# A change to a kernel

A Trainium2 kernel in Tile. Each change is traced through the code before it is run; then its result is given, and at the end why.

## The inputs

From the reference program:

~~~python
D_MODEL = 1024
BATCH = 1
SEQ = 2048
DEPTH = 2
GRID_W = 64
CTX_LEN = 256
N_MIXERS = 2
N_RWKV = (DEPTH + N_MIXERS - 1) // N_MIXERS
N_MLA = DEPTH // N_MIXERS
NORM_EPS = 1e-6
RWKV_HEAD = 64
RWKV_HEADS = D_MODEL // RWKV_HEAD
DECAY_LORA = 64
ICLR_LORA = 64
GN_EPS = 64e-5
N_DIR = 2
MLA_HEADS = 16
QK_NOPE = 64
QK_ROPE = 32
V_HEAD = 64
Q_LORA = 384
KV_LORA = 256
MLA_GATE = MLA_HEADS * V_HEAD
MLA_IN = Q_LORA + KV_LORA + QK_ROPE + MLA_GATE
ROPE_THETA = 10000.0
Q_BLOCK = 128
kernel_name = 'hybrid_rwkv7_mla_dit_prefix'
_drawn_inputs = setup_inputs
def setup_inputs(seed: int = 0) -> dict:
    key = jax.random.key(seed)
    ks = iter(jax.random.split(key, 40))
    nrm = lambda shape, scale: scale * jax.random.normal(next(ks), shape, jnp.float32)
    D, NR, NM = D_MODEL, N_RWKV, N_MLA
    return {
        'x': nrm((BATCH, SEQ, D), 1.0),
        'c': nrm((BATCH, D), 1.0),
        'ctx': nrm((BATCH, CTX_LEN, D), 1.0),
        'c_ctx': nrm((D,), 1.0),
        'norm_g': 1.0 + nrm((DEPTH, D), 0.05),
        'mod_w': nrm((DEPTH, D, 3 * D), 0.5 * D ** -0.5),
        'mod_b': nrm((DEPTH, 3 * D), 0.05),
        'rwkv_mu': jax.random.uniform(next(ks), (NR, 6, D), jnp.float32),
        'rwkv_w_in': nrm((NR, 4, D, D), D ** -0.5),
        'rwkv_w0': jax.random.uniform(next(ks), (NR, N_DIR, D), jnp.float32, -6.0, -1.0),
        'rwkv_w1': nrm((NR, N_DIR, D, DECAY_LORA), D ** -0.5),
        'rwkv_w2': nrm((NR, N_DIR, DECAY_LORA, D), 0.5 * DECAY_LORA ** -0.5),
        'rwkv_a0': nrm((NR, N_DIR, D), 0.1),
        'rwkv_a1': nrm((NR, N_DIR, D, ICLR_LORA), D ** -0.5),
        'rwkv_a2': nrm((NR, N_DIR, ICLR_LORA, D), 0.5 * ICLR_LORA ** -0.5),
        'rwkv_k_k': 0.85 + nrm((NR, D), 0.05),
        'rwkv_k_a': 1.0 + nrm((NR, D), 0.05),
        'rwkv_r_k': nrm((NR, RWKV_HEADS, RWKV_HEAD), 0.1),
        'rwkv_lnx_g': 1.0 + nrm((NR, D), 0.05),
        'rwkv_lnx_b': nrm((NR, D), 0.02),
        'rwkv_w_out': nrm((NR, D, D), D ** -0.5),
        'mla_w_in': nrm((NM, D, MLA_IN), D ** -0.5),
        'mla_q_norm_g': 1.0 + nrm((NM, Q_LORA), 0.05),
        'mla_w_qb': nrm((NM, Q_LORA, MLA_HEADS * (QK_NOPE + QK_ROPE)), Q_LORA ** -0.5),
        'mla_kv_norm_g': 1.0 + nrm((NM, KV_LORA), 0.05),
        'mla_w_kvb': nrm((NM, KV_LORA, MLA_HEADS * (QK_NOPE + V_HEAD)), KV_LORA ** -0.5),
        'mla_w_out': nrm((NM, MLA_GATE, D), MLA_GATE ** -0.5),
        'final_g': 1.0 + nrm((D,), 0.05),
    }
def setup_inputs(seed=0):
    import zlib
    import numpy as np
    out = dict(_drawn_inputs(seed))
    spreads = {}
    factors = {'ctx': 3.32,
     'c_ctx': 4.531,
     'norm_g': 3.912,
     'rwkv_w1': 8.0,
     'rwkv_w2': 8.0,
     'rwkv_a0': 8.0,
     'rwkv_k_k': 3.102,
     'rwkv_k_a': 3.37,
     'rwkv_lnx_g': 8.0,
     'rwkv_lnx_b': 8.0,
     'mla_q_norm_g': 8.0,
     'mla_w_qb': 4.229,
     'mla_kv_norm_g': 8.0}
    for name, (base, spread) in spreads.items():
        noise = np.random.default_rng([zlib.crc32(name.encode()), seed]).standard_normal(out[name].shape)
        drawn = base * np.exp(spread * noise) if base else spread * noise
        out[name] = __import__('jax').numpy.asarray(drawn.astype(out[name].dtype))
    for name, factor in factors.items():
        out[name] = (out[name] * factor).astype(out[name].dtype)
    return out
~~~

## The kernel

This version passes the check below. Parts that the changes do not touch are left out, as marked.

~~~python
import math
from contextlib import ExitStack
import numpy as np
import concourse.bass as bass
import concourse.bacc as _bacc
import concourse.tile as _tile
from concourse import mybir
from concourse.bass_utils import run_bass_kernel_spmd
F32 = mybir.dt.float32
F32R = mybir.dt.float32r
AF = mybir.ActivationFunctionType
ALU = mybir.AluOpType
PSUM = bass.MemoryType.PSUM
DRAM = bass.MemoryType.DRAM
P = 128
D = 1024
KT = 8
NCTX = 256
SEQ = 2048
T = NCTX + SEQ
NH = 16
HD = 64
C = 32
NCH = T // C
SB = 128
NSB = T // SB
CPS = SB // C
KAPPA = math.exp(-0.5)
BLOCKS = [(0, NCTX)] + [(NCTX + 512 * i, 512) for i in range(4)]
QL = 384
KVL = 256
QKD = 96
# ... lines 33 to 38 stand in the diff
    "mod_w": (2, D, 3 * D), "mod_b": (2, 3 * D), "rwkv_mu": (1, 6, D), "rwkv_w_in": (1, 4, D, D),
    "rwkv_w0": (1, 2, D), "rwkv_w1": (1, 2, D, 64), "rwkv_w2": (1, 2, 64, D), "rwkv_a0": (1, 2, D),
    "rwkv_a1": (1, 2, D, 64), "rwkv_a2": (1, 2, 64, D), "rwkv_k_k": (1, D), "rwkv_k_a": (1, D),
    "rwkv_r_k": (1, 16, 64), "rwkv_lnx_g": (1, D), "rwkv_lnx_b": (1, D), "rwkv_w_out": (1, D, D),
    "mla_w_in": (1, D, 1696), "mla_q_norm_g": (1, QL), "mla_w_qb": (1, QL, 1536),
    "mla_kv_norm_g": (1, KVL), "mla_w_kvb": (1, KVL, 2048), "mla_w_out": (1, D, D), "final_g": (D,),
}
def _consts():
    p = np.arange(128)
    ident = np.eye(128, dtype=np.float32)
    ind = np.zeros((128, 8, 32), np.float32)
    indt = np.zeros((128, 8, 128), np.float32)
    for f in range(8):
        ind[p, f, 2 * (f // 4) + p // 64] = 1.0
        indt[32 * (f % 4) + 2 * (f // 4) + p // 64, f, p] = 1.0
    smask = np.broadcast_to((np.arange(512) % C != 0).astype(np.float32), (128, 512))
    s = ((p % 64) % 32)[:, None]
    t = np.arange(32)[None, :]
    isk = (p % 64 < 32)[:, None]
    masks = []
    for d in range(2):
        ts, tr = (t, t) if d == 0 else (31 - t, 31 - t)
        sk = s if d == 0 else 31 - s
        ak = np.where(isk, (sk < t).astype(np.float32), 0.0)
        ar = np.where(isk, sk <= tr, s <= tr).astype(np.float32)
        masks.append(np.concatenate([ak, ar], 1).astype(np.float32))
    eye2 = (p[:, None] % 64 == np.arange(64)[None, :]).astype(np.float32)
    ones = np.ones((128, 128), np.float32)
    parts = {"ident": ident, "ind": ind.reshape(128, 256), "indt": indt.reshape(128, 1024), "smask": smask,
             "amask": np.concatenate(masks, 1), "eye2": eye2, "ones": ones}
    off, cols = {}, []
    n = 0
    for k, v in parts.items():
        off[k] = (n, v.shape[1])
        n += v.shape[1]
        cols.append(v.astype(np.float32))
    return np.ascontiguousarray(np.concatenate(cols, 1)), off
def _rope_tables():
    row = np.repeat(np.arange(SEQ // GRID_W), GRID_W).astype(np.float32)
    col = np.tile(np.arange(GRID_W), SEQ // GRID_W).astype(np.float32)
    inv = (1.0 / (np.float32(10000.0) ** (np.arange(0, 16, 2, dtype=np.float32) / np.float32(16)))).astype(np.float32)
    ang = np.concatenate([row[:, None] * inv, col[:, None] * inv], -1).astype(np.float32)
    cos, sin = np.cos(ang).astype(np.float32), np.sin(ang).astype(np.float32)
    ct = np.concatenate([cos, cos], 1).T
    st = np.concatenate([-sin, sin], 1).T
    return np.ascontiguousarray(np.concatenate([ct, st], 0))
_CONST, _COFF = _consts()
_ROPE = _rope_tables()
def rev(ap, n):
    return bass.AP(ap.tensor, ap.offset + n - 1, [ap.ap[0], [-1, n]])
def revlast(ap):
    step, n = ap.ap[-1]
    return bass.AP(ap.tensor, ap.offset + step * (n - 1), [list(x) for x in ap.ap[:-1]] + [[-step, n]])
def chunked(ap):
    return ap.rearrange("p (c t) -> p c t", t=C)
class Build:
    def __init__(self, nc, tc, ins, out):
        self.nc, self.tc, self.ins, self.out = nc, tc, ins, out
        self.dbg = {}
        self.gcol = {}
    def run(self, upto=99):
        nc, tc = self.nc, self.tc
        with ExitStack() as es:
            self.dp = es.enter_context(tc.tile_pool(name="dram", bufs=1, space=DRAM))
            self.cp = es.enter_context(tc.tile_pool(name="persist", bufs=1))
            self.scratch()
            self.params()
            if upto >= 1:
                self.mod(0)
                self.hidden()
            if upto >= 2:
                with ExitStack() as sv:
                    self.solve_pool(sv)
                    self.project()
                    if upto >= 3:
                        self.scan()
            if upto >= 5:
                self.mla_project()
            if upto >= 6:
                self.attention()
# ... lines 119 to 126 left out
    def scratch(self):
# ... lines 128 to 139 left out
        self.h2T = self.scr("h2T", [KT, P, T])
# ... lines 141 to 198 left out
    def mod_gen(self, l, sp, pp):
# ... lines 200 to 206 left out
        for kt in range(KT):
# ... lines 208 to 213 left out
            yield 5
# ... lines 215 to 259 left out
    def hidden(self):
        nc, ins = self.nc, self.ins
        with self.tc.tile_pool(name="hid_sb", bufs=2) as sp, self.tc.tile_pool(name="hid_ps", bufs=4, space=PSUM) as pp:
            for t0, W in BLOCKS:
                nt = W // P
                src = ins["ctx"][0] if t0 == 0 else ins["x"][0, t0 - NCTX:t0 - NCTX + W, :]
                vi = 1 if t0 == 0 else 0
# ... lines 267 to 285 left out
                nc.sync.dma_start(self.hT[:, :, t0:t0 + W].rearrange("k p t -> p k t"), ht[:, :, :W])
    def project(self):
# ... lines 288 to 291 left out
        with ExitStack() as es:
            bp = es.enter_context(tc.tile_pool(name="pr_big", bufs=1))
# ... lines 294 to 303 left out
            for t0, W in BLOCKS:
                self.project_block(t0, W, bp, wp, tp, pp, ind, indt, smask, w2d)
                if t0 == 0:
# ... lines 307 to 348 left out
    def project_block(self, t0, W, bp, wp, tp, pp, ind, indt, smask, w2d):
        nc, ins, col = self.nc, self.ins, self.col
        lo_edge, hi_edge = t0 in (0, NCTX), t0 + W in (NCTX, T)
        nch = W // C
        c0 = t0 // C
        hb = bp.tile([P, KT, 514], F32, name="hb")
        a, b = (1 if lo_edge else 0), (W + 1 if hi_edge else W + 2)
        nc.sync.dma_start(hb[:, :, a:b], self.hT[:, :, t0 - 1 + a:t0 - 1 + b].rearrange("k p t -> p k t"))
# ... lines 357 to 496 left out
        nc.sync.dma_start(self.bon[:, t0:t0 + W], bo[:, :W])
        lh, ll = lerp_split(2)
        for f in range(KT):
# ... lines 500 to 504 left out
            nc.sync.dma_start(self.vT[f, :, t0:t0 + W], vt[:, :W])
# ... lines 506 to 510 left out
            for e in range(2):
                nc.sync.dma_start(self.vtok[t0:t0 + W, e, f, :].rearrange("(n p) d -> p n d", p=P), vk[:, :W // P, e * 64:(e + 1) * 64])
        for k in range(KT):
            L = lerp(3, k)
            nc.sync.dma_start(self.L3[k, :, t0:t0 + W], L[:, :W])
    def wstream(self, fb, srcs, depth):
        it = iter(srcs)
        q = []
        for _ in range(depth):
            src = next(it, None)
            if src is not None:
                q.append(self.filler_w(fb, src))
        while q:
            yield q.pop(0)
            src = next(it, None)
# ... lines 526 to 537 left out
    def gate_filler(self, fb, pp):
# ... lines 539 to 541 left out
        for t0 in blocks:
            W = min(GB, T - t0)
            lh = fb.tile([P, KT, GB], F32R, name="f_h")
            ll = fb.tile([P, KT, GB], F32R, name="f_l")
            for k in range(KT):
                L = fb.tile([P, GB], F32, name="f_a", bufs=3)
                nc.sync.dma_start(L[:, :W], self.L3[k, :, t0:t0 + W])
                self.split(lh[:, k, :W], ll[:, k, :W], L[:, :W], nc.vector if k % 2 else nc.gpsimd)
            yield 2
            for f in range(KT):
                hi, lo = next(ws)
# ... lines 553 to 557 left out
                nc.sync.dma_start(self.G2[f, :, t0:t0 + W], th)
                yield W / 100
    def presplit_wout(self, fb):
        nc, ins = self.nc, self.ins
        self.wod = self.scrr("wod", [KT, P, 2, KT * P])
        for f in range(KT):
# ... lines 564 to 566 left out
            yield 5
    def wo_stream(self, fb, fs, depth):
# ... lines 569 to 571 left out
        for j in range(len(fs) + depth):
# ... lines 573 to 576 left out
            if j >= depth:
                w = q.pop(0)
                yield w[:, 0], w[:, 1]
    def ro_load(self, fb, b):
        nc = self.nc
        st = {"t0": b * FB}
# ... lines 583 to 601 left out
        nc.scalar.activation(vv, vv, AF.Sqrt, scale=1.0 / HD, bias=self.r_eps)
        nc.vector.reciprocal(vv, vv)
        st["yn"] = []
        for i in range(2):
            y, y1 = ys[i]
            vb = v[:, i, :].rearrange("p (c q) -> p c q", c=4).unsqueeze(3).to_broadcast([P, 4, 4, HD])
            nc.vector.tensor_tensor(y1.rearrange("p a b d -> p (a b d)").rearrange("p (q c d) -> p c q d", q=4, c=4), y, vb, ALU.mult)
            st["yn"].append(y1.rearrange("p a b d -> p (a b d)"))
        bo = fb.tile([P, FB], F32, name="r_sq")
        nc.sync.dma_start(bo, self.bon[:, b * FB:(b + 1) * FB])
        st["bh"] = fb.tile([P, FB], F32R, name="r_bh")
        st["bl"] = fb.tile([P, FB], F32R, name="r_bl")
        self.split(st["bh"], st["bl"], bo)
        return st
    def ro_feat(self, fb, pp, st):
        nc, col = self.nc, self.col
        t0, yn = st["t0"], st["yn"]
        oh = st["oh"] = fb.tile([P, KT, FB], F32R, name="f_h")
        ol = st["ol"] = fb.tile([P, KT, FB], F32R, name="f_l")
        for f in range(KT):
            vt = fb.tile([P, FB], F32, name="r_vt", bufs=3)
            nc.sync.dma_start(vt, self.vT[f, :, t0:t0 + FB])
            g = fb.tile([P, FB], F32, name="r_g", bufs=2)
            nc.sync.dma_start(g, self.G2[f, :, t0:t0 + FB])
            pt = pp.tile([P, 2, FB], F32, name="ps_g")
            for i in range(2):
                nc.tensor.matmul(pt[:, 0, i * P:(i + 1) * P], yn[i][:, f * P:(f + 1) * P], self.ident, is_transpose=True)
            nc.tensor.matmul(pt[:, 1, :], self.r_indt[:, f, :], st["bh"], start=True, stop=False)
            nc.tensor.matmul(pt[:, 1, :], self.r_indt[:, f, :], st["bl"], start=False, stop=True)
            nc.vector.tensor_tensor(vt, vt, pt[:, 1, :], ALU.mult)
            nc.vector.scalar_tensor_tensor(vt, pt[:, 0, :], col["lg"][:, f:f + 1], vt, ALU.mult, ALU.add)
            nc.vector.scalar_tensor_tensor(vt, vt, col["lb"][:, f:f + 1], g, ALU.add, ALU.mult)
            self.split(oh[:, f, :], ol[:, f, :], vt, nc.gpsimd)
            yield 1.0
    def ro_out(self, fb, pp, st, ws):
        nc, ins = self.nc, self.ins
        t0 = st["t0"]
        ctxb = t0 < NCTX
        vi = st["vi"] = 1 if ctxb else 0
        src = ins["ctx"][0] if ctxb else ins["x"][0, t0 - NCTX:t0 - NCTX + FB, :]
        xt = []
        for i in range(2):
            xi = fb.tile([P, D], F32, name="r_x", bufs=2)
            nc.sync.dma_start(xi, src[i * P:(i + 1) * P, :])
            xt.append(xi)
        x1 = st["x1"] = fb.tile([P, KT, FB], F32, name="r_x1")
        acc = st["acc"] = fb.tile([P, FB], F32, name="r_acc")
        yield 0
        for f in range(KT):
            hi, lo = next(ws)
            ps = pp.tile([P, 2, FB], F32, name="ps_g")
            for i in range(2):
                nc.tensor.matmul(ps[:, 1, i * P:(i + 1) * P], xt[i][:, f * P:(f + 1) * P], self.ident, is_transpose=True)
            self.mm3(ps[:, 0, :], hi, lo, st["oh"], st["ol"], FB)
            nc.scalar.copy(x1[:, f, :], ps[:, 1, :])
            nc.vector.scalar_tensor_tensor(x1[:, f, :], ps[:, 0, :], self.gcol[0][:, f, vi:vi + 1], x1[:, f, :], ALU.mult, ALU.add)
            if f == 0:
                nc.scalar.activation(acc, x1[:, f, :], AF.Square)
            else:
                sq = fb.tile([P, FB], F32, name="r_sq")
                nc.scalar.activation(sq, x1[:, f, :], AF.Square)
                nc.gpsimd.tensor_tensor(acc, acc, sq, ALU.add)
            yield 2.6
        if not ctxb:
            nc.sync.dma_start(self.x1T[:, :, t0 - NCTX:t0 - NCTX + FB].rearrange("k p t -> p k t"), x1)
    def ro_norm(self, fb, pp, st):
        nc = self.nc
        t0, vi, x1 = st["t0"], st["vi"], st["x1"]
        sst = pp.tile([P, 2, FB], F32, name="ps_g")
        for i in range(2):
            nc.tensor.matmul(sst[:, 0, i:i + 1], st["acc"][:, i * P:(i + 1) * P], self.ones_c[:, 0:1], start=True, stop=True)
        r = self.rstd(fb, sst[:, 0, 0:2], 2, 1.0 / D, 1e-6)
        dg = []
        for i in range(2):
            dg.append(fb.tile([P, P], F32, name=f"r_dg{i}"))
            nc.gpsimd.tensor_scalar(dg[i], self.ident, r[:, i:i + 1], None, ALU.mult)
        yield 0.2
        pr = pp.tile([P, 2, FB], F32, name="ps_g")
        for i in range(2):
            nc.tensor.matmul(pr[:, 0, i * P:(i + 1) * P], self.ones_c, dg[i], start=True, stop=True)
# ... lines 682 to 691 stand in the diff
        ws = self.wo_stream(fb, [f for _ in order for f in range(KT)], 2)
# ... lines 693 to 712 stand in the diff
        yield from prev
    @staticmethod
    def natb(d, n):
        return n if d == 0 else ((1 - n) if n < 2 else (19 - n))
    def solve_pool(self, es):
        self.svp = es.enter_context(self.tc.tile_pool(name="solve", bufs=1, side="right"))
        self.Nd = [self.scr(f"Nd{i}", [P, 32, 32]) for i in range(2)]
        self.TT = {}
    def solve(self, n):
        nc, sp, Nd = self.nc, self.svp, self.Nd
        JS = 10
        L = sp.tile([P, 32, 32], F32, name="Lt")
        for d in range(2):
            nc.sync.dma_start(L[d * 64:(d + 1) * 64].rearrange("p s t -> p (s t)"), self.Ld[d][self.natb(d, n)])
        Na = sp.tile([P, JS, 32], F32, name="Na")
        Nb = sp.tile([P, 32 - JS, 32], F32, name="Nb")
        nc.gpsimd.memset(Na, 0.0)
        nc.gpsimd.memset(bass.AP(Na.tensor, Na.offset, [Na.ap[0], [33, JS]]), 1.0)
        nc.gpsimd.memset(Nb, 0.0)
        nc.gpsimd.memset(bass.AP(Nb.tensor, Nb.offset + JS, [Nb.ap[0], [33, 32 - JS]]), 1.0)
        for s in range(31):
            for eng, N, j0, j1 in ((nc.vector, Na, 0, min(s + 1, JS)), (nc.gpsimd, Nb, JS, s + 1)):
                k = j1 - j0
                if k <= 0:
                    continue
                w = 31 - s
                tmp = sp.tile([P, 256 if j0 == 0 else 128], F32, name="tmpa" if j0 == 0 else "tmpb")
                tv = tmp[:, :k * w].rearrange("p (j t) -> p j t", t=w)
                eng.tensor_tensor(tv, N[:, 0:k, s:s + 1].to_broadcast([P, k, w]),
                                  L[:, s, s + 1:32].unsqueeze(1).to_broadcast([P, k, w]), ALU.mult)
                eng.tensor_tensor(N[:, 0:k, s + 1:32], N[:, 0:k, s + 1:32], tv, ALU.add)
            if s % 4 == 3:
                yield
        nc.sync.dma_start(Nd[n % 2][:, 0:JS, :], Na)
        nc.sync.dma_start(Nd[n % 2][:, JS:32, :], Nb)
        if n > 0:
            self.load_tt(n)
        yield
    def load_tt(self, n):
        nc = self.nc
        tt = self.ttp.tile([P, 2, 4, 4, 32], F32, name="tt", bufs=2)
        for d in range(2):
            for cls in range(4):
                l0 = d * 64 + cls * 16
                nc.sync.dma_start(tt[32 * cls:32 * cls + 32, d].rearrange("j q g t -> j (q g) t"),
                                  self.Nd[n % 2][l0:l0 + 16].rearrange("w j t -> j w t"))
        self.TT[n] = tt
    def scan(self):
        nc, ins, tc = self.nc, self.ins, self.tc
        JS = 10
        HP_CHAIN, HP_AA = 3000, 1500
        with ExitStack() as es:
            bp = es.enter_context(tc.tile_pool(name="sc_big", bufs=1))
            sp = es.enter_context(tc.tile_pool(name="sc_sb", bufs=2))
            pp = es.enter_context(tc.tile_pool(name="sc_ps", bufs=2, space=PSUM))
            es.enter_context(tc.manual_schedule(engines={mybir.EngineType.PE}))
            amask = bp.tile([P, 2, 64], F32, name="amask")
            o, n = _COFF["amask"]
            nc.sync.dma_start(amask.rearrange("p a b -> p (a b)"), ins["consts"][:, o:o + n])
            eye2 = bp.tile([P, 64], F32, name="eye2")
            o, n = _COFF["eye2"]
            nc.sync.dma_start(eye2, ins["consts"][:, o:o + n])
            BIG = [[bp.tile([P, NH, 2, 128], F32, name=f"big{d}{i}") for i in range(2)] for d in range(2)]
            for i in range(2):
                for d in range(2):
                    for e in range(2):
                        for cc in range(2):
                            eng = nc.vector if (i + cc) % 2 else nc.gpsimd
                            eng.tensor_copy(BIG[d][i][e * 64:(e + 1) * 64, e::2, 1, cc * 64:(cc + 1) * 64],
                                            eye2[e * 64:(e + 1) * 64, :].unsqueeze(1).to_broadcast([64, 8, 64]))
            SVU = [[bp.tile([P, 2, 8, 64], F32, name=f"svu{d}{i}") for i in range(2)] for d in range(2)]
            for d in range(2):
                for i in range(2):
                    nc.gpsimd.memset(SVU[d][i], 0.0)
            KBh = {}
            def nat(d, i):
                n, cc = i // CPS, i % CPS
                return self.natb(d, n) * CPS + (cc if d == 0 else 3 - cc)
            def big(d, i):
                return BIG[d][(i // 2) % 2], (nat(d, i) % 2) * 64
# ... lines 793 to 808 left out
            def aa(i):
                for d in range(2):
# ... lines 811 to 813 left out
                    for half in range(2):
# ... lines 815 to 826 left out
                        yield
            solve, TT = self.solve, self.TT
            def step(i, aag, fillin):
# ... lines 830 to 838 left out
                    for h in range(NH):
                        r = slice(32 * (h % 4), 32 * (h % 4) + 32)
                        nc.tensor.matmul(xp[r, h // 4, :], B[:, h, 0, k:k + 32], S[:, h % 2, h // 2, :], start=True, stop=True)
                    X[d] = sp.tile([P, 4, 64], F32, name="xs")
                    nc.scalar.copy(X[d], xp)
                def u_of(d):
                    (B, k), S = BK[d], SV[d]
                    up = pp.tile([P, 4, 64], F32, name="ps_xu", bufs=2)
                    for h in range(NH):
                        cls, q = h % 4, h // 4
                        r = slice(32 * cls, 32 * cls + 32)
                        nc.tensor.matmul(up[r, q, :], tt[r, d, q, cs[d] % 4, :], X[d][r, q, :], start=True, stop=True)
                    for cls in range(4):
                        e = cls % 2
                        ur = slice(96, 128) if e == 0 else slice(32, 64)
                        dst = S[ur, e, cls // 2:8:2, :]
                        if cls < 2:
                            nc.vector.tensor_copy(dst, up[32 * cls:32 * cls + 32, :, :])
                        else:
                            nc.scalar.copy(dst, up[32 * cls:32 * cls + 32, :, :])
                def s_of(d):
                    (B, k), S, c = BK[d], SV[d], cs[d]
                    nx = SVU[d][(i + 1) % 2]
                    ps = pp.tile([P, 8, 64], F32, name="ps_s", bufs=1)
                    for h in range(NH):
                        e = h % 2
                        nc.tensor.matmul(ps[e * 64:(e + 1) * 64, h // 2, :], B[:, h, 1, k:k + 64], S[:, e, h // 2, :], start=True, stop=True)
                    for e in range(2):
                        r = slice(e * 64, (e + 1) * 64)
                        nc.vector.tensor_tensor(nx[r, e, :, :], ps[r, :, :], self.EC[d][r, :, c:c + 1].to_broadcast([64, 8, 64]), ALU.mult)
                def y_of(d):
                    (B, k), S, c = BK[d], SV[d], cs[d]
                    yp = pp.tile([P, 4, 64], F32, name="ps_xu", bufs=2)
                    for h in range(NH):
                        cls, q = h % 4, h // 4
                        nc.tensor.matmul(yp[32 * cls:32 * cls + 32, q, :], B[:, h, 0, k + 32:k + 64], S[:, h % 2, h // 2, :], start=True, stop=True)
                    ys = sp.tile([P, 4, 64], F32, name="ys")
                    nc.scalar.copy(ys, yp)
                    nc.sync.dma_start(self.yd[d][c // 8][c % 8].rearrange("k t x -> (k t) x"), ys.rearrange("p q d -> p (q d)"))
                    if i + 2 < NCH:
                        load_v(d, i + 2)
                def hp(fn, d):
                    with tc.high_priority(HP_CHAIN):
                        fn(d)
                hp(x_of, 0)
                hp(x_of, 1)
                hp(u_of, 0)
                next(aag, None)
                hp(u_of, 1)
                rate = self.fill_rate[0 if i < 47 else 1] / 3
                fillin(rate)
                if not last:
                    hp(s_of, 0)
                next(aag, None)
                hp(y_of, 0)
                fillin(rate)
                if not last:
                    hp(s_of, 1)
                next(aag, None)
                hp(y_of, 1)
                fillin(rate)
            def run_all(g):
                for _ in g:
                    pass
            def filler():
                with tc.tile_pool(name="sc_m", bufs=1, side="right") as fb:
                    yield from self.mod_gen(1, fb, pp)
                with tc.tile_pool(name="sc_f", bufs=1, side="right") as fb:
                    yield from self.gate_filler(fb, pp)
                    yield from self.presplit_wout(fb)
                with tc.tile_pool(name="sc_r", bufs=1, side="right") as fb:
                    self.ones_c = fb.tile([P, P], F32, name="ones_c")
                    nc.vector.memset(self.ones_c, 1.0)
                    self.r_eps = fb.tile([P, 1], F32, name="r_eps")
                    nc.vector.memset(self.r_eps, 64e-5)
                    self.r_indt = self.load_indt(fb, fb, "f_w", bufs=3)
                    order = ((0, 8), (4, 47), (5, 47), (3, 55), (6, 55), (2, 63), (7, 63), (1, 71), (8, 71))
                    yield from self.readout_filler(fb, pp, order)
            self.credit = 0.0
            fill = filler()
# ... lines 919 to 925 stand in the diff
                for i in range(2):
                    load_v(d, i)
            load_half(0)
            run_all(aa(0))
            run_all(aa(1))
            load_half(1)
            sol = None
            for i in range(NCH):
                n, cc = i // CPS, i % CPS
                self.now = i
                aag = aa(i + 2) if i + 2 < NCH else iter(())
                step(i, aag, fillin)
                if i % 2 == 1 and i // 2 + 2 < NCH // 2:
                    load_half(i // 2 + 2)
                if cc == 0 and n + 1 < NSB:
                    sol = solve(n + 1)
                if sol is not None:
                    for _ in range(3):
                        next(sol, None)
                    if cc == 3:
                        run_all(sol)
                        sol = None
                run_all(aag)
            self.now = 99
            run_all(fill)
    fill_rate = (5.4, 10.5)
    def load_wres(self, pool, src, kt, n, name, stage):
        nc = self.nc
        hi = pool.tile([P, kt, n], F32R, name=name + "_hi")
        lo = pool.tile([P, kt, n], F32R, name=name + "_lo")
        for k in range(kt):
            for m in range(0, n, 1024):
                w = min(1024, n - m)
                raw = stage.tile([P, 1024], F32, name="wstage")
                nc.sync.dma_start(raw[:, :w], src[k * P:(k + 1) * P, m:m + w])
                nc.scalar.copy(hi[:, k, m:m + w], raw[:, :w])
                nc.gpsimd.tensor_tensor(lo[:, k, m:m + w], raw[:, :w], hi[:, k, m:m + w].bitcast(F32), ALU.subtract)
        return hi, lo
    def gate_rows(self, pool, l, i, name):
        nc = self.nc
        g = pool.tile([P, D], F32, name=name)
        nc.sync.dma_start(g, self.gates[l][i:i + 1, :].to_broadcast([P, D]))
        nc.vector.tensor_scalar(g, g, 0.5, None, ALU.mult)
        return g
    def split(self, hi, lo, src, eng=None):
        nc = self.nc
        nc.scalar.copy(hi, src)
        (eng or nc.vector).tensor_tensor(lo, src, hi.bitcast(F32), ALU.subtract)
    def out_tile(self, pp, oh, ol, wh, wl, i, n):
        nc = self.nc
        ps = pp.tile([P, 512], F32, name="ps_o")
        for k in range(KT):
            a, b = oh[:, k, i * P:(i + 1) * P], ol[:, k, i * P:(i + 1) * P]
            x, y = wh[:, k, n * 512:(n + 1) * 512], wl[:, k, n * 512:(n + 1) * 512]
            nc.tensor.matmul(ps, a, x, start=k == 0, stop=False)
            nc.tensor.matmul(ps, a, y, start=False, stop=False)
            nc.tensor.matmul(ps, b, x, start=False, stop=k == KT - 1)
        return ps
    def mla_project(self):
        nc, ins, tc, col = self.nc, self.ins, self.tc, self.col
        self.qT = self.scr("qT", [NH, QKD, SEQ])
        self.kT = self.scr("kTd", [NH, 64, T])
        self.kpe = self.scr("kpe", [32, T])
        self.V = self.scr("V", [T, D])
        self.mG = self.scr("mG", [KT, P, SEQ])
        with ExitStack() as es:
            bp = es.enter_context(tc.tile_pool(name="ml_big", bufs=1))
            wp = es.enter_context(tc.tile_pool(name="ml_w", bufs=2))
            tp = es.enter_context(tc.tile_pool(name="ml_t", bufs=2))
            pp = es.enter_context(tc.tile_pool(name="ml_ps", bufs=3, space=PSUM))
            ones = bp.tile([P, P], F32, name="m_ones")
            o, n = _COFF["ones"]
            nc.sync.dma_start(ones, ins["consts"][:, o:o + n])
            rope = bp.tile([P, SEQ], F32, name="m_rope")
            for i in range(2):
                nc.sync.dma_start(rope[i * 64:(i + 1) * 64, :], ins["rope"])
            wqh = bp.tile([P, 3, NH, P], F32R, name="wq_hi")
            wql = bp.tile([P, 3, NH, P], F32R, name="wq_lo")
            wq = ins["mla_w_qb"][0].rearrange("(k p) (h m) -> k p h m", p=P, m=QKD)
            for k in range(3):
# ... lines 1006 to 1022 left out
            for t0, W in BLOCKS:
                ctxb = t0 == 0
                lh = bp.tile([P, KT, 512], F32R, name="hh")
                ll = bp.tile([P, KT, 512], F32R, name="hl")
                for k in range(KT):
                    hf = tp.tile([P, 512], F32, name="hf")
                    nc.sync.dma_start(hf[:, :W], self.h2T[k, :, t0:t0 + W])
# ... lines 1030 to 1068 left out
                else:
                    xs = slice(t0 - NCTX, t0 - NCTX + W)
# ... lines 1071 to 1074 left out
                nc.sync.dma_start(self.kpe[:, t0:t0 + W], kp[0:32, :W])
                if not ctxb:
                    xs = slice(t0 - NCTX, t0 - NCTX + W)
# ... lines 1078 to 1087 left out
                for p in range(8):
# ... lines 1089 to 1092 left out
                    nc.sync.dma_start(self.kT[2 * p:2 * p + 2, :, t0:t0 + W].rearrange("h d t -> (h d) t"), kt[:, :W])
                for i in range(W // P):
                    for n in range(2):
# ... lines 1096 to 1104 left out
                        nc.sync.dma_start(self.V[t0 + i * P:t0 + (i + 1) * P, n * 512:(n + 1) * 512], vt)
# ... lines 1106 to 1115 left out
    def attention(self):
# ... lines 1117 to 1121 left out
        with ExitStack() as es:
            bp = es.enter_context(tc.tile_pool(name="at_k", bufs=2))
# ... lines 1124 to 1147 left out
            def prepass(p, g, kk):
                res = []
                for h2 in range(2):
# ... lines 1151 to 1158 left out
                    for t in range(4):
                        mx = tp.tile([P, 8], F32, name="mx", bufs=4)
                        for j, (k0, kw) in enumerate(KBS):
# ... lines 1162 to 1164 left out
                            yield
# ... lines 1166 to 1172 left out
            def main(p, g, kk, v, qq, bg):
# ... lines 1174 to 1181 left out
                for kt in range(NK):
                    for h2 in range(2):
# ... lines 1184 to 1196 left out
                        next(bg, None)
# ... lines 1198 to 1204 left out
                    next(bg, None)
# ... lines 1206 to 1235 left out
    def finish(self):
        nc, ins, tc = self.nc, self.ins, self.tc
        with ExitStack() as es:
            bp = es.enter_context(tc.tile_pool(name="fi_big", bufs=1))
# ... lines 1240 to 1245 left out
            for b in range(4):
# ... lines 1247 to 1254 left out
                x1 = bp.tile([P, KT, 512], F32, name="fx1")
                nc.sync.dma_start(x1, self.x1T[:, :, q0:q0 + 512].rearrange("k p t -> p k t"))
                ss = tp.tile([P, 8], F32, name="fss")
                for i in range(4):
                    for n in range(2):
# ... lines 1260 to 1264 left out
                        for f in range(4):
                            nc.tensor.matmul(px[:, f * P:(f + 1) * P], x1[:, n * 4 + f, i * P:(i + 1) * P], self.ident, is_transpose=True)
# ... lines 1267 to 1288 left out
~~~

## The check

Each version is built for the chip and then run in the instruction-level simulator with its race detector on. The run must end, and the outputs must be finite and agree with the reference within bounds. A version can fail by a data race, a semaphore race, a deadlock, NaN or inf, wrong values, a read of memory that it has not written, or a refusal by the build. The simulator fills memory that was never written with NaN and refuses most reads of bytes that still belong to an earlier tile. Tile gives a tile its slot at its first write; tiles of one tag take their slots in the order in which the code first writes them, while other ready work may be reordered; a deadlock over slots is found when the kernel is built. The race detector takes semaphore waits and drains, with what follows from them, as order. Queue order serves between TensorE's matmuls and transposes, except in the row-tile case below; on another engine it does not order a compute instruction's write after an earlier compute instruction's read, whatever the distance. It also counts as data races, when nothing orders them, two engines on one PSUM bank and 32-partition quadrant, reads included; two matmuls from different row tiles of one tiling mode into one bank and quadrant; and two Pool instructions in which different Q7 cores both read or both write the same 16 partitions, the cores being counted from each operand's start partition. A wait on an engine's compute instruction covers its earlier compute instructions. Most reads of SBUF or PSUM bytes last written under another tensor's name are refused, padding included.

## Change 1, to the kernel above

~~~diff
--- before.py
+++ after.py
@@ -33,6 +33,7 @@
 GRID_W = 64
 SCALE = 1.0 / math.sqrt(QKD)
 FB = 256
+BREAK = 1000
 GB = 512
 _SHAPES = {
     "x": (1, SEQ, D), "c": (1, D), "ctx": (1, NCTX, D), "c_ctx": (D,), "norm_g": (2, D),
@@ -682,10 +683,10 @@
         rb = fb.tile([P, FB], F32, name="r_acc")
         nc.scalar.copy(rb, pr[:, 0, :])
         for f in range(KT):
-            h = fb.tile([P, FB], F32, name="r_vt", bufs=3)
-            (nc.gpsimd if f % 2 else nc.vector).tensor_tensor(h, x1[:, f, :], rb, ALU.mult)
+            h = x1[:, f, :]
+            (nc.gpsimd if f % 2 else nc.vector).tensor_tensor(h, h, rb, ALU.mult)
             nc.scalar.activation(h, h, AF.Identity, scale=self.A1[:, f, vi:vi + 1], bias=self.B1[:, f, vi:vi + 1])
-            nc.sync.dma_start(self.h2T[f, :, t0:t0 + FB], h)
+        nc.sync.dma_start(self.h2T[:, :, t0:t0 + FB].rearrange("k p t -> p k t"), x1)
         yield 0.6
     def readout_filler(self, fb, pp, order):
         ins = self.ins
@@ -693,20 +694,20 @@
         prev = iter(())
         nxt = None
         for j, (b, at) in enumerate(order):
-            while self.now < at:
-                yield next(prev, 99)
+            while self.now <= at:
+                yield next(prev, BREAK)
             st = nxt
             if st is None:
                 st = self.ro_load(fb, b)
-                yield 99
+                yield BREAK
             nxt = None
             yield next(prev, 0)
             for f, c in enumerate(self.ro_feat(fb, pp, st)):
                 yield c
                 if f == 3:
                     yield next(prev, 0)
-            yield 99
-            if j + 1 < len(order) and self.now >= order[j + 1][1]:
+            yield BREAK
+            if j + 1 < len(order) and self.now > order[j + 1][1]:
                 nxt = self.ro_load(fb, order[j + 1][0])
             yield from self.ro_out(fb, pp, st, ws)
             prev = self.ro_norm(fb, pp, st)
@@ -919,7 +920,8 @@
             def fillin(rate):
                 self.credit = min(self.credit + rate, rate)
                 while self.credit > 0:
-                    self.credit -= next(fill, 99)
+                    c = next(fill, BREAK)
+                    self.credit = 0.0 if c == BREAK else self.credit - c
             self.ttp = sp
             self.load_tt(0)
             for d in range(2):
~~~

### Trace

1. Hunks in order.
   - `BREAK = 1000`: a new module constant.
   - `ro_norm`: `h` changes from an `r_vt` tile (three slots) to the view `x1[:, f, :]` of the `r_x1` tile. The multiply and the Identity activation now overwrite `x1`. Eight per-feature stores to `h2T[f, :, ...]` become one store of all of `x1`.
   - `readout_filler`: the gates change from `now < at` to `now <= at` and from `now >= order[j + 1][1]` to `now > order[j + 1][1]`. Every 99 becomes `BREAK`.
   - `fillin`: a `BREAK` sets the credit to 0.0, where 99 was subtracted before.

2. Is `BREAK` safe as a signal? Ordinary costs are 0, 0.2, 0.6, 1.0, 2, 2.6, 5 and `W / 100` (at most 5.12), so none equals 1000.
   - In `fillin`, `c == BREAK` gives credit 0.0, `while self.credit > 0` is false, and the call returns.
   - An exhausted `fill` gives `next(fill, BREAK)`, which also ends the loop.
   - The next call computes min(0 + rate, rate) = rate, which is 5.4/3 = 1.8 before step 47 and 3.5 from then on.
   - `c` is local to `fillin`, and `self.now = i` precedes `step`. No endless Python loop arises.

3. The old debt of 99 at 3.5 per call held the filler back for about 28 calls, more than nine steps. Now it resumes at the next call, so readouts are emitted much earlier, among the scan steps. Can a block's load now be emitted before its `yd` writes? A read traced before the write would get no dependency on it.
   - A block is FB = 256 tokens, or 8 chunks and two SBs. Forward chunk c is written at step c.
   - Backward, `natb(1, n)` is 1-n for n<2 and 19-n otherwise.
   - Block 0 holds chunks 0..7: forward steps 0..7, backward n=0,1, steps 0..7. The gate opens at now=9.
   - Block 4 holds SBs 8 and 9: forward ends at step 39; backward n=11 and 10, steps 40..47. Its last write is in `y_of(1)` of step 47, after two of that step's `fillin` calls. With `now <= 47` the load is emitted at now=48 or later, after that write.
   - Block 5 holds SBs 10 and 11: backward steps 32..39, forward 40..47. Gate 47 holds.
   - Block 3: backward n=13 and 12, steps 48..55; block 6: forward 48..55. Gate 55 holds for both.
   - Blocks 2 and 7 end at 63, and blocks 1 and 8 at 71. The last two start only after `self.now = 99` and `run_all(fill)`.
   The strict comparison is exactly what the early resume needs, including at the `nxt` preload, which uses the same strict form. The lines of `ro_load` that read `yd` are left out, but all rows of the block precede it in code.

4. Is `ro_norm` of the previous block complete before the next block writes its one-slot `r_x1`? The printed part yields 0.2, then 0.6 after the store. `readout_filler` advances `prev` once before `ro_feat` and again at `f == 3`; the waiting loop may advance it sooner. Both pieces are therefore traced before the next `ro_out` requests `r_x1`. The new tile's first write, `nc.scalar.copy(x1[:, f, :], ps[:, 1, :])`, waits for the release of the old tile, which covers the new `h2T` store. The last block's tail comes from `yield from prev`.

5. Does overwriting `x1` damage an earlier reader? For non-context blocks `ro_out` stores `x1` to `x1T` first, and `finish` needs those unnormalised values.
   - The DMA is traced before `tensor_tensor(h, h, rb, ALU.mult)`. Tile records write-after-read through the tile's access history and emits a wait on the DMA's completion, so queue order is not relied on.
   - The Square activations reading `x1[:, f, :]` are on ScalarE; the multiplies are on VectorE or Pool, and Tile adds that wait too.
   - The sum of squares went into `acc` before, so `r` and `rb` do not depend on the overwritten values.
   - For block 0 there is no `x1T` store, and nothing printed reads its raw `x1` again.

6. Inside the loop, f=0 runs on VectorE, f=1 on Pool, and f=7 on Pool. Each writes its own 256 columns, then ScalarE rewrites the same columns after a cross-engine wait.
   - Element-for-element in-place operands are legal; two SBUF inputs make the VectorE multiply a form without a 2-port mode, so the split halves that the Trainium skill warns about for overlapping single-source copies do not occur. Both inputs start at partition 0, in one quadrant.
   - On Pool each core keeps its own 16 partitions for inputs and output.
   - Neighbouring Pool instructions write different columns, and a core's partitions are the same in each operand, so no different cores meet on one partition group.

7. The new store: `self.h2T[:, :, t0:t0 + FB].rearrange("k p t -> p k t")` has shape [128, 8, 256], equal to `x1`, float32 to float32 on the SP queue. The DRAM tensor is [8, 128, 2304]; the last block has t0=2048 and ends at 2304. Only the DRAM side is rearranged, and SBUF keeps its partitions in dim 0. Runs are 1 KiB: 128 × 8 = 1024 runs, 64 per engine, far below the Trainium skill's 65,535 limit. All eight columns have been written before it, and Tile makes the DMA wait for the eight activations. Coverage of `h2T` by nine blocks is unchanged for `mla_project`.

8. Can the denser interleaving jam slots under the manual TensorE order?
   - Each `ps_g` use of the readout completes its TensorE writes and its readers are traced before a yield: `pt` in one feature trip, `ps` in one trip, `sst` before 0.2, `pr` before 0.6. No generator holds a half-written `ps_g` tile while another requests one.
   - TensorE readout instructions depend only on earlier TensorE work: `yd` from past steps and the previous block's norm. Code order is thus a valid order.
   - `nxt = self.ro_load(...)` replaces `r_bh`, `r_bl` and the `yn` tiles only after all eight `ro_feat` trips consumed them; `r_sq` is used by `bo` and then by `sq` in code order. `ro_out` needs only `oh`, `ol`, the input rows and weights.
   - `r_vt` loses a user and no tag grows, so space does not rise.

9. Weighing: no step reaches a failure. The riskiest access is the in-place multiply on `x1` beside the pending `x1T` store, closed by Tile's write-after-read wait on that DMA; next is the early `yd` read, closed by `while self.now <= at:`. What remains is uncertainty about left-out lines and about the scheduler under a new interleaving. The forecast is a pass.

Verdict before the run: it passes the check (chance of passing: 88 in 100).

### Result

The version passed the check.

## Why change 1 passed

A near version produced NaN or inf:

~~~text
NonfiniteError: yd1_1_80 has 32768 nan elements, 100%
~~~

From that version to this one:

~~~diff
--- before.py
+++ after.py
@@ -695,5 +695,5 @@
         nxt = None
         for j, (b, at) in enumerate(order):
-            while self.now < at:
+            while self.now <= at:
                 yield next(prev, BREAK)
             st = nxt
@@ -708,5 +708,5 @@
                     yield next(prev, 0)
             yield BREAK
-            if j + 1 < len(order) and self.now >= order[j + 1][1]:
+            if j + 1 < len(order) and self.now > order[j + 1][1]:
                 nxt = self.ro_load(fb, order[j + 1][0])
             yield from self.ro_out(fb, pp, st, ws)
~~~

The riskiest place is the readout gate. The load of a block's scan output must be traced after the last `yd` write of that block. A read traced earlier gets no dependency on the later write and finds memory never written.

In `step`, two `fillin(rate)` calls come before `hp(y_of, 1)`. While `self.now` is 71, the backward store of that step is therefore not yet traced at those two points. Block 1 (chunks 8 to 15) gets its backward results in steps 64 to 71, and step 71 writes chunk 8, `self.yd[1][1][0]`. With `self.now < at` and `self.now >= order[j + 1][1]`, a gate of 71 already opens inside step 71. With `<=` and `>` it opens only at `self.now = 99`.

The message fits: `yd1_1_80 has 32768 nan elements, 100%`. One `ys` store is 128 × 256 = 32768 elements, exactly one chunk, and the prefix fits direction 1, block 1. The suffix is not explained by a printed line, so the exact chunk is likely. That earlier gates did not fail first is likely due to a filler backlog.

The kernel before the change had the loose gates. Its break cost of 99 left a debt lasting dozens of `fillin` calls, which likely kept resumption off the gate step; no printed line guarantees that. The rule comes from the code's trace order and the checker's NaN fill.

On a chip. No chip run of this version is shown, and a pass in the simulator leaves that open.

The trace in hindsight. Step 3 decided it: it placed the load after `y_of(1)` of the gate step and tied the strict comparison to the early resume. The near version's run confirms this, at gate 71, where the step had worked gate 47 in detail.

Step 8 has two false phrases. "depend only on earlier TensorE work" is wrong: `xt` comes by DMA, and `st["bh"]` from ScalarE after a DMA. "`ro_out` needs only `oh`, `ol`, the input rows and weights" omits `self.gcol[0]` and `self.ident`. Neither changes the outcome.

The pass settles the doubt about slots and TensorE order in this build, and the in-place `x1` under the simulator. Step 3 rested on left-out `ro_load` lines for the `yd` reads.

To carry over. When a filler between scan steps is made to resume sooner, compare each gate step with the last write its reads need, and with the filler calls inside that same step that precede the write.
